# A change to a kernel

A Trainium2 kernel in raw Bass. Each change is traced through the code before it is run; then its result is given, and at the end why.

## The inputs

From the reference program:

~~~python
D_MODEL = 1024
BATCH = 1
SEQ = 256
DEPTH = 2
DEC_BATCH = 8
DEC_SEQ = 1
PAST_LEN = 2048
PAGE_SIZE = 128
EPS = 1e-6
N_EVEN = (DEPTH + 1) // 2
N_ODD = DEPTH // 2
MEM_LEN = 256
X_HEADS = 4
X_HEAD_DIM = D_MODEL // X_HEADS
A_CHUNK = 128
A_HEADS = 8
A_CH = D_MODEL
A_HEAD_DIM = A_CH // A_HEADS
B_INNER = D_MODEL
B_HEAD_DIM = 64
B_HEADS = B_INNER // B_HEAD_DIM
B_GROUPS = 2
B_HPG = B_HEADS // B_GROUPS
B_STATE = 128
B_CONV = 4
B_CONV_DIM = B_INNER + 2 * B_GROUPS * B_STATE
B_CHUNK = 128
IN0 = 2 * A_CH + B_INNER + B_CONV_DIM + B_HEADS
SPLIT0 = [A_CH, 2 * A_CH, 2 * A_CH + B_INNER, 2 * A_CH + B_INNER + B_CONV_DIM]
MIX0 = A_CH + B_INNER
C_KDIM = 128
C_HEADS = D_MODEL // C_KDIM
C_VDIM = D_MODEL // C_HEADS
C_CHUNK = 64
F_DENSE = 2816
N_EXPERTS = 8
TOP_K = 2
F_EXPERT = 3584
kernel_name = 'hybrid_gmlp_ssd_hgrn2_memxattn_step'
~~~

The reference program's inputs, by name, type and shape:

~~~text
x_prompt: float32 [1, 256, 1024]
x_sample: float32 [8, 1, 1024]
mem_prompt: float32 [1, 256, 1024]
cache_mem_k: float32 [2, 8, 256, 4, 256]
cache_mem_v: float32 [2, 8, 256, 4, 256]
state_conv: float32 [1, 8, 3, 1536]
state_ssm: float32 [1, 8, 2, 8, 64, 128]
state_hgrn: float32 [1, 8, 8, 128, 128]
norm_mix_pre: float32 [2, 1024]
norm_mix_post: float32 [2, 1024]
norm_x_pre: float32 [2, 1024]
norm_x_post: float32 [2, 1024]
norm_ffn_pre: float32 [2, 1024]
norm_ffn_post: float32 [2, 1024]
norm_mem: float32 [2, 1024]
xa_wq: float32 [2, 1024, 1024]
xa_wk: float32 [2, 1024, 1024]
xa_wv: float32 [2, 1024, 1024]
xa_wo: float32 [2, 1024, 1024]
ev_w_in: float32 [1, 1024, 4624]
a_ws: float32 [1, 8, 128, 128]
a_bs: float32 [1, 8, 128]
a_ln_g: float32 [1, 1024]
a_ln_b: float32 [1, 1024]
b_conv_w: float32 [1, 4, 1536]
b_conv_b: float32 [1, 1536]
b_dt_bias: float32 [1, 16]
b_a_log: float32 [1, 16]
b_d: float32 [1, 16]
b_norm: float32 [1, 1024]
ev_w_out: float32 [1, 2048, 1024]
ffn_w_gate: float32 [1, 1024, 2816]
ffn_w_up: float32 [1, 1024, 2816]
ffn_w_down: float32 [1, 2816, 1024]
od_w_in: float32 [1, 1024, 4096]
hgrn_lb_logits: float32 [2, 1024]
c_norm: float32 [1, 1024]
od_w_out: float32 [1, 1024, 1024]
moe_router: float32 [1, 1024, 8]
moe_w_gate: float32 [1, 8, 1024, 3584]
moe_w_up: float32 [1, 8, 1024, 3584]
moe_w_down: float32 [1, 8, 3584, 1024]
~~~

## The kernel

This version passes the check below. Parts that the changes do not touch are left out, as marked.

~~~python
from contextlib import ExitStack
import concourse.bass as bass
from concourse import mybir
ALU = mybir.AluOpType
ACT = mybir.ActivationFunctionType
F32 = mybir.dt.float32
F32R = mybir.dt.float32r
U32 = mybir.dt.uint32
I32 = mybir.dt.int32
X = mybir.AxisListType.X
P = 128
D = 1024
DC = D // P
TP = 256
NB = 8
# ... lines 16 to 18 left out
PERS = 28688
ARENA = 40788
MEM = 256
# ... lines 22 to 25 left out
FD = 2816
FC = FD // P
# ... lines 28 to 30 left out
SL = 512
NSL = FE // SL
KB = 4
BLK = KB * SL
# ... lines 35 to 37 left out
QRING = 4
ORDER = [("gate", 0), ("up", 0)]
for _s in range(1, NSL):
    ORDER += [("gate", _s), ("up", _s), ("down", _s - 1)]
ORDER += [("down", NSL - 1)]
QUARTERS = [(kind, s, i) for kind, s in ORDER for i in range(4)]
NQ = len(QUARTERS)
NBLK = NQ // 2
assert NBLK % MRING == 0 and NQ % QRING == 0
LAST = {(kind, s): q for q, (kind, s, i) in enumerate(QUARTERS) if i == 3}
# ... lines 48 to 57 stand in the diff
    h_rows = nc.dram_tensor("h_rows", [T, D], F32, kind="Internal").ap()
    oe_rows = nc.dram_tensor("expert_rows", [(STEPS_MAX + 1) * P, D], F32, kind="Internal").ap()
    with ExitStack() as ctx:
# ... lines 61 to 64 left out
        hid_hi_, hid_lo_ = parts_at("hid_hi", RING * BLK, FC * T), parts_at("hid_lo", RING * BLK + FC * T, FC * T)
# ... lines 66 to 68 left out
        wr_ = ctx.enter_context(nc.sbuf_tensor("weight_parts", [P, QRING, 2, QF], F32R))
        xr_ = ctx.enter_context(nc.sbuf_tensor("token_parts", [P, 4224], F32R))
        ps = ctx.enter_context(nc.psum_tensor("banks", [P, 8, 512], F32))
        made = {}
        def S(name):
            if name not in made:
                made[name] = ctx.enter_context(nc.semaphore(name))
            return made[name]
# ... lines 77 to 89 left out
        HT = split(keep(DC * T), DC)
        MT = split(keep(DC * T), DC)
        keep(DC * MEM)
        ident, ones, triu, tris, mneg, iota = (keep(P) for _ in range(6))
        onehot = split(keep(NB * P, NB), NB)
        head_of = keep(D, SSM_HEADS)
        bsr = ar[32:33, pos[0] - D:pos[0]]
# ... lines 97 to 100 left out
        def gain(kind, layer, c):
            return par[:, kind * 16 + layer * 8 + c:kind * 16 + layer * 8 + c + 1]
# ... lines 103 to 130 left out
        wsT = split(at(PERS + 3 * 2112 + 1024, 1024), DC)
# ... lines 132 to 148 left out
        MG = [split(at(PERS + o_ * 2112, 2048), DC) for o_ in (3, 2)]
# ... lines 150 to 196 left out
        x_hi, x_lo = (split(xr_[:, i * 2112:(i + 1) * 2112], DC) for i in range(2))
# ... lines 198 to 268 left out
        def n_of(name, i=0):
            return first[name] + i
# ... lines 271 to 287 left out
        def bank(n):
            return ps[:, n % 4, :]
# ... lines 290 to 292 left out
        tile_done = S("tile_done")
        part_used = S("block_part_used")
# ... lines 295 to 297 left out
        lo_made = S("dense_lo_made")
        def weights(name, w, tile_w=P, tiles_per=None, koff=0):
            k, n = w.shape
            t = first[name]
            for c0 in range(0, n, SL):
                cols = min(SL, n - c0)
# ... lines 304 to 364 left out
        def quarter_of(q):
            b, half, cols, _, _ = quarters[q]
            raw_q = slot(b % RING)[:, half * 2 * cols:(half + 1) * 2 * cols]
            return raw_q, wr_[:, q % QRING, 0, 0:2 * cols], wr_[:, q % QRING, 1, 0:2 * cols]
# ... lines 369 to 371 left out
        NORMS = [(MIX_PRE, 0, 1), (MIX_POST, 0, 0), (X_PRE, 0, 1), (X_POST, 0, 0), (F_PRE, 0, 1),
# ... lines 373 to 378 left out
        def _(sp):
# ... lines 380 to 395 left out
            for b, (src, kc_, cols, _, _) in enumerate(blocks):
# ... lines 397 to 401 left out
                if b - 2 in kv_last:
                    g_ = kv_last.index(b - 2)
                    l, name, c0 = KV[g_]
                    sp.wait_ge(empty["a"], emptied(n_of(f"kv{g_}", 1))[1])
# ... lines 406 to 419 left out
            with sp.Fori(0, rounds_v) as r:
                with sp.Fori(0, NE) as e:
                    it = sp.snap(r * NE + e)
                    for j in range(NBLK):
                        kind, s, i = QUARTERS[2 * j]
                        sp.wait_ge(S("lo_made"), it * NQ + 2 * j + 2)
# ... lines 426 to 434 left out
        def _(pool):
# ... lines 436 to 459 left out
            g.affine_select(out=head_of, in_=head_of, compare_op=ALU.is_ge, fill=0.0, base=63,
                            pattern=[[-1, D]], channel_multiplier=64).then_inc(S("consts_ready"), 1)
# ... lines 462 to 499 left out
            for l in range(2):
# ... lines 501 to 504 left out
                else:
                    pool.wait_ge(tile_done, done(n_of("out1", 7)))
# ... lines 507 to 509 left out
                def load_cache(j):
# ... lines 511 to 517 left out
                    i, _ = cache_of(l, j)
# ... lines 519 to 529 left out
                if l == 0:
                    pool.wait_ge(S("v_cache_used"), NB)
                    pool.wait_ge(tile_done, done(n_of("xo0", 7)))
# ... lines 533 to 541 left out
                    pool.wait_ge(tile_done, done(n_of("down", 7)))
# ... lines 543 to 579 left out
            pool.wait_ge(tile_done, done(n_of("xo1", 7)))
            g.dma_start(wr, a["moe_router"][0].rearrange("(k p) e -> p k e", p=P)).then_inc(S("router_loaded"), 16)
            g.dma_start(gb, a["norm_ffn_post"][1:2, :].broadcast_to([P, D])).then_inc(S("gb_loaded"), 16)
# ... lines 583 to 628 left out
        def _(pe):
            mm, tr = nc.tensor.matmul, nc.tensor.transpose
            at_block = [0]
            def take(n):
                if n >= 4:
                    who, count = emptied(n - 4)
                    pe.wait_ge(empty[who], count)
                return bank(n)
            def next_block():
# ... lines 638 to 640 left out
                _, kc_, cols, _, _ = blocks[b]
                return split(slot(b % RING)[:, 0:kc_ * cols], kc_)
            def project(name, rhs, kchunks, cols, between=None, norm=None):
                n = n_of(name)
                for c0 in range(0, cols, SL):
                    width = min(SL, cols - c0)
                    nt = (width + P - 1) // P
                    for k0 in range(0, kchunks, KB):
                        w = next_block()
                        ks = min(KB, kchunks - k0)
                        for i in range(nt):
                            m = min(P, width - i * P)
                            b = take(n + i) if k0 == 0 else bank(n + i)
                            for k in range(ks):
                                if norm is not None and c0 == 0 and i == 0:
                                    wait_norm(norm, k0 + k + 1)
                                last = mm(b[0:m, 0:T], w[:, k, i * P:i * P + m], rhs[:, k0 + k, :],
                                          start=(k0 + k == 0), stop=(k0 + k == kchunks - 1))
                            if k0 + ks == kchunks:
                                last.then_inc(tile_done, 1)
                            elif i == nt - 1:
                                last.then_inc(part_used, 1)
                            if between is not None:
                                between()
                    n += nt
            at_quarter = [0]
            def project_split(name, cols, hi_x, lo_x, ready=None, chunks=DC, sums=None, beside=None):
                n = n_of(name)
                for c0 in range(0, cols, SL):
                    width = min(SL, cols - c0)
                    nt = width // P
                    for k0 in range(0, chunks, 2):
                        q = at_quarter[0]
                        at_quarter[0] += 1
                        if sums is not None and c0 == 0 and k0 == 6:
                            square_sum(sums, 4), square_sum(sums, 5), square_sum(sums, 6), square_sum(sums, 7)
                        pe.wait_ge(lo_made, q + 1)
                        _, hi, lo = quarter_of(q)
                        for i in range(nt):
                            b = take(n + i) if k0 == 0 else bank(n + i)
                            for k in range(2):
                                c = k0 + k
                                if ready is not None and c0 == 0 and i == 0:
                                    ready(c)
                                part = slice(k * width + i * P, k * width + (i + 1) * P)
                                mm(b[:, 0:T], hi[:, part], hi_x(c), start=(c == 0), stop=False)
                                mm(b[:, 0:T], hi[:, part], lo_x(c), start=False, stop=False)
                                last = mm(b[:, 0:T], lo[:, part], hi_x(c), start=False, stop=(c == chunks - 1))
                            if k0 + 2 == chunks:
                                last.then_inc(tile_done, 1)
                            elif i == nt - 1:
                                last.then_inc(part_used, 1)
                        if beside is not None:
                            beside()
                        if sums is not None and c0 == 0 and k0 < 4:
                            square_sum(sums, k0), square_sum(sums, k0 + 1)
                        if k0 % KB == 2 or k0 + 2 == chunks:
                            at_block[0] += 1
                    n += nt
            def token_hi(c):
                return x_hi[:, c, :]
            def token_lo(c):
                return x_lo[:, c, :]
            def parts_of(name):
                def ready(c):
                    pe.wait_ge(S("x_lo_made"), PARTS[name] + c + 1)
                return ready
            def project_kv(g, half):
                w = next_block()
                for m in range(2):
                    b = take(n_of(f"kv{g}", m)) if half == 0 else bank(n_of(f"kv{g}", m))
                    for k in range(KB):
                        last = mm(b, MG[KV[g][0]][:, KB * half + k, m * P:(m + 1) * P], w[:, k, :],
                                  start=(half == 0 and k == 0), stop=(half == 1 and k == KB - 1))
                    if half:
# ... lines 716 to 721 stand in the diff
                for src, p_, f_ in items:
                    last = tr(b[0:f_, col:col + p_], src, ident[0:p_, 0:p_])
                    col += p_
                last.then_inc(tile_done, 1)
            def square_sum(k, c):
                pe.wait_ge(S("squares_ready"), DC * k + c + 1)
                sq = MT if NORMS[k][2] else HT
# ... lines 729 to 734 left out
            def wait_norm(k, chunks=DC):
                pe.wait_ge(S("normed"), DC * NORMED.index(k) + chunks)
            pe.wait_ge(S("consts_ready"), 1)
            pe.wait_ge(S("x_loaded"), 32)
            for c in range(DC):
                transposes(n_of("xT", c), [(xin[0:n, g, c * P:(c + 1) * P], n, P)
                                           for g, (_, n) in enumerate(GROUPS)])
# ... lines 742 to 746 left out
            project("xbc", HT, DC, CONV_CH, norm=0)
            pe.wait_ge(S("mem_by_act"), 4)
            for c in range(DC):
                for m in range(2):
                    last = tr(ps[:, 4 + c // 2, (2 * (c % 2) + m) * P:(2 * (c % 2) + m + 1) * P],
# ... lines 752 to 758 stand in the diff
                b = take(n + i)
                for c in range(4):
# ... lines 761 to 764 left out
            for j in range(2):
                for half in range(2):
                    b = take(n)
# ... lines 768 to 771 left out
            b = take(n)
# ... lines 773 to 777 left out
            b = take(n)
# ... lines 779 to 781 left out
            b = take(n_of("cb"))
# ... lines 783 to 790 left out
                for i in range(2):
                    tr(ps[:, 5, (2 * j + i) * 16:(2 * j + i) * 16 + 16], dtr[i][:, j * P:(j + 1) * P], ident[0:16, 0:16])
# ... lines 793 to 799 stand in the diff
                last = mm(b[:, 0:T], ones, V[:, c, :], start=(c == 0), stop=(c == DC - 1))
            last.then_inc(tile_done, 1)
# ... lines 802 to 806 left out
            def csb(i):
                j, hq = i // 4, i % 4
                b = take(n_of(f"csb{i}"))
# ... lines 810 to 828 left out
            def states(j):
                pe.wait_ge(S("xw_ready"), j + 1)
                for g in range(2):
                    b = take(n_st(2 * j + g))
# ... lines 833 to 835 left out
            for i in range(4):
                project_kv(i // 2, i % 2)
# ... lines 838 to 840 left out
            project_kv(2, 0)
            states(1)
            project_kv(2, 1)
# ... lines 844 to 846 left out
            project_kv(3, 0)
            ssd(5)
            project_kv(3, 1)
# ... lines 850 to 852 left out
            for half in range(2):
                b = take(n_of("sfT", half))
# ... lines 855 to 862 left out
            def beside_u():
# ... lines 864 to 869 left out
                if i == 10:
                    pe.wait_ge(S("y_ssd_used"), 8)
                    pe.wait_ge(S("v_squares"), DC)
                    for c in range(DC):
# ... lines 874 to 881 stand in the diff
                for c in range(4):
# ... lines 883 to 889 stand in the diff
                    b = take(n_of("vtm", 2 * j + half))
                    for c in range(4):
# ... lines 892 to 898 stand in the diff
                    last = mm(ps[:, 4 + 2 * g, 0:T], ones, HT[:, 4 * g + c, :], start=(c == 0), stop=(c == 3))
            last.then_inc(S("gate_done"), 1)
            for half in range(2):
                b = take(n_of("avT", half))
# ... lines 903 to 909 left out
            pe.wait_ge(empty["v"], emptied(n_of("wsT", 1))[1])
            for h in range(8):
                b = take(n_of("mixA", h))
                mm(split(b[:, 0:TP], 2), ones[32:33, :], bsr[:, h * P:(h + 1) * P].unsqueeze(1).broadcast_to([1, 2, P]),
                   start=True, stop=False, skip_group_check=True)
                for j in range(2):
                    last = mm(b[:, j * P:(j + 1) * P], v_tm[:, j, h * P:(h + 1) * P], wsT[:, h, :], start=False, stop=(j == 1),
                              skip_group_check=True)
                last.then_inc(tile_done, 1)
            project_split("out0", D, lambda c: x_hi[:, c, :] if c < DC else z_hi[:, c - DC, :],
                          lambda c: x_lo[:, c, :] if c < DC else z_lo[c - DC], parts_of("out0"), 2 * DC)
            square_sums(1)
            def attention(l, k_post, k_pre):
                project_split(f"q{l}", D, token_hi, token_lo, parts_of(f"q{l}"), sums=k_pre)
                pe.wait_ge(empty["v"], emptied(n_of(f"q{l}", 7))[1])
                for half in range(2):
                    b = take(n_of(f"qs{l}", half))
# ... lines 927 to 930 left out
                for c in range(DC):
                    b = take(n_of(f"kT{l}", c))
# ... lines 933 to 943 left out
                for i in range(4):
                    g, hp = i // 2, i % 2
                    b = take(n_of(f"sc{l}", i))
# ... lines 947 to 955 left out
                b = take(n_of(f"sT{l}"))
# ... lines 957 to 961 left out
                for h in range(XH):
                    b = take(n_of(f"pT{l}", h))
# ... lines 964 to 1073 left out
            for h in range(8 + 2):
# ... lines 1075 to 1086 left out
                if h >= 2:
                    b = take(n_of(f"hn{h - 2}"))
                    pe.wait_ge(S("ho_squares"), h)
                    mm(b[:, 0:T], ones, HT[:, h - 2, :], start=True, stop=True).then_inc(tile_done, 1)
# ... lines 1091 to 1153 left out
            with pe.Fori(0, steps_v) as it_:
                it = pe.snap(it_)
                pe.wait_ge(S("xe_ready"), it + 1)
                for q, (kind, s, i) in enumerate(QUARTERS):
                    hi, lo = wr_[:, q % QRING, 0, :], wr_[:, q % QRING, 1, :]
# ... lines 1159 to 1164 left out
                    pe.wait_ge(S("lo_made"), it * NQ + 2 * MRING + q + 1)
                    if kind == "down":
                        for half in range(2):
                            cols = slice(half * 512, (half + 1) * 512)
# ... lines 1169 to 1173 left out
                    else:
                        out = ps[:, 2 * (s % 2) + (kind == "up"), :]
                        for k in range(2):
                            cols = slice(k * SL, (k + 1) * SL)
# ... lines 1178 to 1211 left out
        def _(act):
            f = nc.scalar.activation
            hi_count = [0]
            def make_hi(qs):
                for q in qs:
                    b = quarters[q][0]
                    act.wait_ge(loaded[b % RING], 16 * (b // RING + 1))
                    if q >= QRING:
                        sem, value = quarters[q - QRING][3]
                        act.wait_ge(sem, value)
                    raw_q, hi, _ = quarter_of(q)
                    f(hi, raw_q, ACT.Copy).then_inc(S("dense_hi_made"), 1)
                    hi_count[0] = q + 1
            def first_hi(name):
                make_hi(range(hi_count[0], needed(n_of(name) - 1) + 2))
            def tile(n):
                make_hi(ahead_of(n, hi_count[0], 3))
                act.wait_ge(tile_done, done(n))
                return bank(n)
            def hi_ahead(n, lead=3):
                make_hi(ahead_of(n, hi_count[0], lead))
# ... lines 1233 to 1235 left out
            def copies(name, dsts, view=lambda b: b):
                for i, dst in enumerate(dsts):
                    b = tile(n_of(name, i))
                    f(dst, view(b), ACT.Copy).then_inc(empty["a"], 1)
            def block_out(name):
                for c in range(DC):
                    b = tile(n_of(name, c))
                    f(HT[:, c, :], b[:, 0:T], ACT.Square).then_inc(S("squares_ready"), 1)
                    f(MT[:, c, :], b[:, 0:T], ACT.Copy).then_inc(empty["a"], 1)
            def root(k):
                act.wait_ge(S("square_sums_done"), k + 1)
                f(rs, ps[:, 4, 0:T], ACT.Sqrt, bias=eps_c, scale=1.0 / D).then_inc(S("root_ready"), 1)
            def squares_of_x(k):
                kind, layer, _ = NORMS[k]
                for c in range(DC):
                    act.wait_ge(S("x_updated"), DC * posts.index(k - 1) + c + 1)
                    if k in SPLIT_NORMS:
                        f(x_hi[:, c, :], XT[:, c, :], ACT.Copy, scale=gain(kind, layer, c)).then_inc(S("x_hi_made"), 1)
                    f(MT[:, c, :], XT[:, c, :], ACT.Square).then_inc(S("squares_ready"), 1)
            for c in range(DC):
                b = tile(n_of("xT", c))
                f(MT[:, c, :], b[:, 0:T], ACT.Square).then_inc(S("squares_ready"), 1)
                f(XT[:, c, :], b[:, 0:T], ACT.Copy).then_inc(empty["a"], 1)
            act.wait_ge(S("eps_ready"), 1)
            root(0)
            act.wait_ge(S("lb_diff"), 1)
# ... lines 1262 to 1267 stand in the diff
                f(raws[:, c, 3, :], b[:, TP:T], ACT.Copy).then_inc(empty["a"], 1)
                if c == 3:
# ... lines 1270 to 1273 left out
                    f(mrs[:, 2:4], mrs[:, 0:2], ACT.Sqrt, bias=eps_c, scale=1.0 / D).then_inc(S("mem_by_act"), 1)
                if c == 7:
                    act.wait_ge(S("mem_rs_ready"), 1)
# ... lines 1277 to 1287 stand in the diff
            f(exd[:, 0:8], dtr[1][:, TP:T], ACT.Exp)
            f(exd[:, 8:16], dtr[0][:, TP:T], ACT.Copy).then_inc(S("dt_by_act"), 1)
# ... lines 1290 to 1295 stand in the diff
            copies("tr0", [conv_o[:, i * 512:(i + 1) * 512] for i in range(3)], lambda b: b[0:11, :])
            for i in range(4):
                b = tile(n_of("tr0", 3 + i))
                f(x_tm[:, i // 2, (i % 2) * 512:(i % 2 + 1) * 512], b, ACT.Copy).then_inc(empty["a"], 1)
            b = tile(n_of("tr0", 7))
            f(b_tm.rearrange("p j n -> p (j n)"), b, ACT.Copy).then_inc(empty["a"], 1)
# ... lines 1302 to 1307 stand in the diff
                f(Z[:, c, :], b[:, 0:T], ACT.Silu).then_inc(empty["a"], 1)
            act.wait_ge(S("dec_in"), 1)
# ... lines 1310 to 1318 left out
            def kv_out(g):
# ... lines 1320 to 1323 left out
                copies(f"kv{g}", [kv_tile[:, m, :] for m in range(2)])
# ... lines 1325 to 1333 left out
            def decay(b_):
                act.wait_ge(S(f"state_loaded{b_ % 4}"), 16 * (b_ // 4 + 1))
# ... lines 1336 to 1341 stand in the diff
            for c in range(DC):
                f(v_sq[:, c, :], V[:, c, :], ACT.Square).then_inc(S("v_squares"), 1)
            for c in range(DC):
                b = tile(n_of("u", c))
                f(U[:, c, :], b[:, 0:T], ACT.Gelu_apprx_tanh).then_inc(empty["a"], 1)
# ... lines 1347 to 1353 stand in the diff
            decay(6)
            kv_out(5)
# ... lines 1356 to 1358 left out
                f(V[:, c, :], V[:, c, :], ACT.Identity, bias=par[:, LNB + c:LNB + c + 1]).then_inc(S("v_normed"), 1)
            kv_out(6)
# ... lines 1361 to 1366 stand in the diff
            kv_out(7)
            copies("avT", [av_o[:, i * 512:(i + 1) * 512] for i in range(2)], lambda b: b[0:NB, :])
            first_hi("out0")
            for c in range(DC):
                act.wait_ge(S("ya_ready"), c + 1)
                f(x_hi[:, c, :], U[:, c, :], ACT.Copy).then_inc(S("x_hi_made"), 1)
            act.wait_ge(S("gate_done"), 1)
            for g in range(2):
                f(rsg[:, g, :], ps[:, 4 + 2 * g, 0:T], ACT.Sqrt, bias=eps_c, scale=2.0 / D).then_inc(S("gate_root"), 1)
            make_hi(range(hi_count[0], hi_count[0] + 2))
            for c in range(DC):
                act.wait_ge(S("yb_ready"), c + 1)
                f(z_hi[:, c, :], Z[:, c, :], ACT.Copy).then_inc(S("x_hi_made"), 1)
            block_out("out0")
            def attention(l, k_post, k_pre):
                first_hi(f"q{l}")
                root(k_post)
                squares_of_x(k_pre)
                hi_ahead(n_of(f"q{l}", 0), 2)
                root(k_pre)
                hi_ahead(n_of(f"q{l}", 7))
                copies(f"qs{l}", [q_s[:, i * 512:(i + 1) * 512] for i in range(2)], lambda b: b[0:NB, :])
                copies(f"kT{l}", [KT[:, c, :] for c in range(DC)], lambda b: b[:, 0:MEM])
# ... lines 1390 to 1401 left out
                for c in range(DC):
                    b = tile(n_pv(l, c))
                    f(x_hi[:, c, 0:TP], b[:, 0:TP], ACT.Copy).then_inc(S("x_hi_made"), 1)
                block_out(f"xo{l}")
                if l == 0:
                    first_hi("gate0")
                root(k_pre + 1)
                squares_of_x(k_pre + 2)
                if l == 0:
                    hi_ahead(n_of("gate0", 0), 2)
                root(k_pre + 2)
            attention(0, 1, 2)
            for i, n in enumerate(FGROUPS):
                for j in range(n):
                    hi_ahead(n_of(f"gate{i}", j))
                    activate(gtmp[j], ACT.Silu, f"gate{i}", j)
                for j in range(n):
                    make_hi(ahead_of(n_of(f"up{i}", j), hi_count[0], 3))
                    act.wait_ge(empty["v"], emptied(n_of(f"up{i}", j))[1])
                    f(hid_hi[:, 4 * i + j, :], hid[j], ACT.Copy).then_inc(S("x_hi_made"), 1)
            block_out("down")
            first_hi("f")
            root(5)
            squares_of_x(6)
            hi_ahead(n_of("f", 0), 2)
            root(6)
            for c in range(DC):
                hi_ahead(n_of("f", c))
# ... lines 1430 to 1432 left out
            hi_ahead(n_of("f", 7), 4)
# ... lines 1434 to 1454 left out
            for i in range(4):
                b = tile(n_of("iT", i))
                f(i_tm[:, i // 2, (i % 2) * 512:(i % 2 + 1) * 512], b, ACT.Copy).then_inc(empty["a"], 1)
            for i in range(4):
                b = tile(n_of("kT", i))
                f(kp_tm[:, i // 2, (i % 2) * 512:(i % 2 + 1) * 512], b, ACT.Copy).then_inc(empty["a"], 1)
            act.wait_ge(S("ho_samples"), 1)
            f(HT[:, :, TP:T], E[:, :, TP:T], ACT.Square).then_inc(S("ho_squares"), 1)
            for h in range(8 + 2):
                if h < 8:
                    b = tile(n_of(f"ho{h}"))
                    f(HT[:, h, 0:TP], b[:, 0:TP], ACT.Square).then_inc(S("ho_squares"), 1)
                    f(E[:, h, 0:TP], b[:, 0:TP], ACT.Copy).then_inc(empty["a"], 1)
# ... lines 1468 to 1472 left out
            for h in range(8 + 2):
                if h < 8:
                    f(BC[:, h, :], BC[:, h, :], ACT.Exp, scale=-0.5).then_inc(S("e_ready"), 1)
                if h >= 2:
                    act.wait_ge(S("ho_gated"), h - 1)
                    f(x_hi[:, h - 2, :], E[:, h - 2, :], ACT.Copy).then_inc(S("x_hi_made"), 1)
# ... lines 1479 to 1483 left out
            for i in range(6):
# ... lines 1485 to 1487 left out
                f(h_tok[0:nt, g, half * 512:(half + 1) * 512], b[0:nt, :], ACT.Copy).then_inc(empty["a"], 1)
# ... lines 1489 to 1491 left out
            def tokens_hi():
                for half in range(2):
                    f(xe_hi[:, half * 512:(half + 1) * 512], ps[:, 2 + half, :], ACT.Copy).then_inc(S("xe_hi_made"), 1)
            def copy_oe():
                f(oe[:, 0:512], ps[:, 4, :], ACT.Copy)
                f(oe[:, 512:D], ps[:, 5, :], ACT.Copy).then_inc(S("oe_copied"), 1)
            for g, (t0, nt) in enumerate(GROUPS):
                for half in range(2):
                    act.wait_ge(S("x_tok_done"), 2 * g + half + 1)
                    f(x_tok[0:nt, g, half * 512:(half + 1) * 512], ps[0:nt, half, :], ACT.Copy).then_inc(S("x_tok_ready"), 1)
# ... lines 1502 to 1504 left out
            with act.Fori(0, steps_v) as it_:
                it = act.snap(it_)
                def expert_hi(q):
# ... lines 1508 to 1512 left out
                    f(wr_[:, q % QRING, 0, :], quarter(q), ACT.Copy).then_inc(S("hi_made"), 1)
                for q in range(NQ):
                    event = q - QRING
                    kind, s, i = QUARTERS[event] if event >= 0 else ("", 0, 0)
# ... lines 1517 to 1520 left out
                    if kind == "gate" and i == 3:
                        act.wait_ge(S("quarter_used"), it * NQ + q + 1)
                        f(sg[s % 2], ps[:, 2 * (s % 2), :], ACT.Silu).then_inc(S("silu_done"), 1)
                    if event in TURN:
                        s = TURN[event]
                        act.wait_ge(S("h_transposed"), it * NSL + s + 1)
                        f(hT_hi[s % 2], ps[:, 6, :], ACT.Copy).then_inc(S("hT_hi_made"), 1)
# ... lines 1528 to 1535 left out
            for g, (t0, nt) in enumerate(GROUPS):
# ... lines 1537 to 1539 left out
                f(frs[0:nt, 3 + g:4 + g], frs[0:nt, g:g + 1], ACT.Sqrt, bias=eps_c[0:nt], scale=1.0 / D) \
                    .then_inc(S("y_root"), 1)
        @block.vector
        def _(dve):
# ... lines 1544 to 1550 left out
            lo_count = [0]
            def make_lo(qs):
                for q in qs:
                    raw_q, hi, lo = quarter_of(q)
                    dve.wait_ge(S("dense_hi_made"), q + 1)
                    TT(lo, raw_q, hi.bitcast(F32), ALU.subtract).then_inc(lo_made, 1)
                    lo_count[0] = q + 1
            def first_lo(name):
                make_lo(range(lo_count[0], needed(n_of(name) - 1) + 2))
            def lo_through(name, i, lead=0):
                make_lo(ahead_of(n_of(name, i), lo_count[0], lead))
            def tile(n):
                make_lo(ahead_of(n, lo_count[0], 2))
                dve.wait_ge(tile_done, done(n))
                return bank(n)
            def copied(n):
                make_lo(ahead_of(n, lo_count[0], 2))
                dve.wait_ge(empty["a"], emptied(n)[1])
            def finish_norm(k):
                kind, layer, pre = NORMS[k]
# ... lines 1571 to 1574 left out
                if pre:
                    for c in range(DC):
                        STT(out=HT[:, c, :], in0=XT[:, c, :], scalar=gain(kind, layer, c), in1=rs,
                            op0=ALU.mult, op1=ALU.mult).then_inc(S("normed"), 1)
                else:
                    for c in range(DC + 3):
                        if c < DC:
                            STT(out=MT[:, c, :], in0=MT[:, c, :], scalar=gain(kind, layer, c), in1=rs,
# ... lines 1583 to 1585 left out
                            TT(XT[:, c - 1, :], XT[:, c - 1, :], MT[:, c - 1, :], ALU.add).then_inc(S("x_updated"), 1)
                        if c >= 3 and k + 1 in SPLIT_NORMS:
                            dve.wait_ge(S("x_hi_made"), PARTS[SPLIT_NORMS[k + 1]] + c - 2)
# ... lines 1589 to 1594 stand in the diff
            v.memset(eps_c, EPS).then_inc(S("eps_ready"), 1)
            b = tile(n_of("par"))
            v.tensor_copy(par, b[:, 0:220]).then_inc(empty["v"], 1)
            dve.wait_ge(empty["v"], 1)
            TT(omlb, par[:, LB + 8:LB + 16], par[:, LB:LB + 8], ALU.subtract).then_inc(S("lb_diff"), 1)
# ... lines 1600 to 1605 left out
            for c4 in range(3):
# ... lines 1607 to 1618 left out
                for k in range(4):
                    w = par[:, CW + 12 * k + 4 * c4:CW + 12 * k + 4 * c4 + 4].unsqueeze(2).broadcast_to([P, 4, NB])
                    link(TT(tmp if k else xs, raws[:, 4 * c4:4 * c4 + 4, k, :], w, ALU.mult))
                    if k:
                        ins = TT(xs, xs, tmp, ALU.add)
                        if k < 3:
                            link(ins)
# ... lines 1626 to 1642 stand in the diff
            link(TT(z_, z_, e_, ALU.mult))
            link(TT(z2_, z_, z_, ALU.mult))
# ... lines 1645 to 1655 stand in the diff
            dve.wait_ge(S("xbc_ready"), CC)
            TT(exc[:, :, 8:16], exc[:, :, 8:16], XBC[:, 0:DC, TP:T], ALU.mult).then_inc(S("exc_ready"), 1)
            b = tile(n_of("vmean"))
            for c in range(DC):
                last = STT(out=V[:, c, :], in0=b[:, 0:T], scalar=-1.0 / D, in1=V[:, c, :], op0=ALU.mult, op1=ALU.add)
# ... lines 1661 to 1664 left out
            TT(small[:, 160:192], small[:, 192:224], small[:, 128:160], ALU.subtract).then_inc(S("dec_in"), 1)
# ... lines 1666 to 1670 left out
            def lmat(i):
# ... lines 1672 to 1677 left out
                for h in range(4):
                    last = STT(out=Lm[i % 2][:, h * P:(h + 1) * P], in0=b[:, h * P:(h + 1) * P],
                               scalar=cs[:, j, 4 * hq + h:4 * hq + h + 1], in1=mneg, op0=ALU.subtract, op1=ALU.add)
# ... lines 1681 to 1720 left out
            def sample_state(b_):
                dve.wait_ge(S("bc_spread"), b_ + 1)
                b = ps[:, 4 + 2 * (b_ % 2), :]
                if b_:
                    dve.wait_ge(S("s0_used"), b_)
                for g in range(2):
                    last = TT(t2[:, 4 * g:4 * g + 4, :], b[:, g * P:(g + 1) * P].unsqueeze(1).broadcast_to([P, 4, P]),
                              exc[:, 4 * g:4 * g + 4, 8 + b_:9 + b_].broadcast_to([P, 4, P]), ALU.mult)
                link(last)
                dve.wait_ge(S("s0_decayed"), b_ + 1)
                link(TT(s0[b_ % 4], s0[b_ % 4], t2, ALU.add))
                for g in range(2):
                    last = TT(t2[:, 4 * g:4 * g + 4, :], s0[b_ % 4][:, 4 * g:4 * g + 4, :],
                              b[:, 256 + g * P:256 + (g + 1) * P].unsqueeze(1).broadcast_to([P, 4, P]), ALU.mult)
# ... lines 1735 to 1753 stand in the diff
            link(TT(xs, xs, ysum, ALU.add))
            TT(Z, Z, XBC[:, 0:DC, :], ALU.mult).then_inc(S("yz_ready"), 1)
# ... lines 1756 to 1760 left out
            dve.wait_ge(S("s0_used"), NB)
            link(TT(tmp, V[:, :, TP:T], wb[:, 0:8].unsqueeze(2).broadcast_to([P, DC, NB]), ALU.mult))
# ... lines 1763 to 1771 stand in the diff
                    b = tile(n_of("mixA", h))
                    TT(U[:, h, 0:TP], U[:, h, 0:TP], b[:, 0:TP], ALU.mult).then_inc(empty["v"], 1)
                    dve.wait_ge(empty["v"], emptied(n_of("mixA", h))[1])
                    v.sem_inc(S("ya_ready"), 1)
                if h >= 2:
                    part_lo(x_lo[:, h - 2, :], U[:, h - 2, :], x_hi[:, h - 2, :], "out0", h - 2).then_inc(S("x_lo_made"), 1)
            dve.wait_ge(S("gate_root"), 2)
            link(v.reciprocal(rsg, rsg))
            make_lo(range(lo_count[0], lo_count[0] + 2))
            for c in range(DC + 2):
# ... lines 1782 to 1784 left out
                if c >= 2:
                    part_lo(z_lo[c - 2], Z[:, c - 2, :], z_hi[:, c - 2, :], "out0", DC + c - 2).then_inc(S("x_lo_made"), 1)
            lo_through("out0", 7)
            def attention(l, k_post, k_pre):
                first_lo(f"q{l}")
                finish_norm(k_post)
                lo_through(f"q{l}", 0)
                finish_norm(k_pre)
                for c in range(DC):
                    b = tile(n_of(f"q{l}", c))
                    STT(out=QT[:, c, :], in0=b[:, 0:T], scalar=(D // XH) ** -0.5, in1=rs, op0=ALU.mult, op1=ALU.mult) \
# ... lines 1796 to 1820 left out
                def prompt_probs(i):
# ... lines 1822 to 1824 left out
                    TT(PR[:, g, 2 * hp:2 * hp + 2, :], PR[:, g, 2 * hp:2 * hp + 2, :],
                       sm[:, 2 * i:2 * i + 2].unsqueeze(2).broadcast_to([P, 2, MEM]), ALU.mult).then_inc(S("probs_ready"), 1)
# ... lines 1827 to 1841 left out
                for c in range(DC):
# ... lines 1843 to 1847 left out
                    dve.wait_ge(S("x_hi_made"), PARTS[f"xo{l}"] + c + 1)
# ... lines 1849 to 1857 left out
                TT(x_lo[:, :, TP:T].rearrange("p (h d) b -> p h d b", d=2), o_new,
                   x_hi[:, :, TP:T].bitcast(F32).rearrange("p (h d) b -> p h d b", d=2), ALU.subtract).then_inc(S("o_samples"), 1)
                v.sem_inc(S("x_lo_made"), DC)
# ... lines 1861 to 1868 left out
            for i, n in enumerate(FGROUPS):
                for j in range(n):
                    times_rs(f"gate{i}", j, gtmp[j]).then_inc(empty["v"], 1)
# ... lines 1872 to 1878 left out
                for j in range(n + 1):
# ... lines 1880 to 1883 left out
                    if j:
                        c = 4 * i + j - 1
                        part_lo(hid_lo[:, c, :], hid[j - 1], hid_hi[:, c, :], "down", c).then_inc(S("x_lo_made"), 1)
# ... lines 1887 to 1893 left out
            dve.wait_ge(S("activated"), FC + DC)
# ... lines 1895 to 1909 left out
            dve.wait_ge(S("activated"), FC + 2 * DC)
# ... lines 1911 to 1981 left out
            for h in range(8 + 2):
# ... lines 1983 to 1991 left out
                if h >= 2:
                    part_lo(x_lo[:, h - 2, :], E[:, h - 2, :], x_hi[:, h - 2, :], "out1", h - 2).then_inc(S("x_lo_made"), 1)
# ... lines 1994 to 2047 left out
            v.sem_inc(S("lo_made"), 2 * MRING)
# ... lines 2049 to 2057 left out
            def tokens_lo(made_hi):
                for half in range(2):
                    cols = slice(half * 512, (half + 1) * 512)
# ... lines 2061 to 2091 left out
            with dve.Fori(0, steps_v) as it_:
                it = dve.snap(it_)
                nxt = dve.snap(it + 1)
                for q in range(NQ):
                    event = q - QRING
                    kind, s, i = QUARTERS[event] if event >= 0 else ("", 0, 0)
# ... lines 2098 to 2109 left out
                    if event in TURN:
                        s = TURN[event]
                        dve.wait_ge(S("hT_hi_made"), it * NSL + s + 1)
                        TT(hT_lo[s % 2], ps[:, 6, :], hT_hi[s % 2].bitcast(F32), ALU.subtract).then_inc(S("hT_ready"), 1)
# ... lines 2114 to 2116 left out
                    TT(wr_[:, q % QRING, 1, :], quarter(q), wr_[:, q % QRING, 0, :].bitcast(F32), ALU.subtract) \
                        .then_inc(S("lo_made"), 1)
# ... lines 2119 to 2123 left out
            def whole(g):
# ... lines 2125 to 2166 left out
~~~

## The check

Each version is built for the chip and then run in the instruction-level simulator with its race detector on. The run must end, and the outputs must be finite and agree with the reference within bounds. A version can fail by a data race, a semaphore race, a deadlock, NaN or inf, wrong values, a read of memory that it has not written, or a refusal by the build. The simulator fills memory that was never written with NaN and refuses most reads of bytes that still belong to an earlier tile.

## Change 1, to the kernel above

~~~diff
--- before.py
+++ after.py
@@ -48,10 +48,10 @@
 TURN = {LAST["gate", s + 1] if s + 1 < NSL else LAST["down", NSL - 2] - 2: s for s in range(NSL)}
 PLACES, TOKENS = 12, LAST["up", NSL - 1]
 STEPS_MAX = 3 * NE
-SPLIT = {"out0", "xo0", "down", "out1", "xo1", "q0", "q1", "f", "q", "i", "g"} | {f"{kind}{i}" for kind in ("gate", "up") for i in range(6)}
+SPLIT = {"v", "z", "kv4", "kv5", "kv6", "kv7", "out0", "xo0", "down", "out1", "xo1", "q0", "q1", "f", "q", "i", "g"} | {f"{kind}{i}" for kind in ("gate", "up") for i in range(6)}
 SPLIT_NORMS = {2: "q0", 4: "gate0", 6: "f", 8: "q1"}
 PARTS, _made = {}, 0
-for _name, _n in (("out0", 2 * DC), ("q0", DC), ("xo0", DC), ("gate0", DC), ("down", FC), ("f", DC), ("out1", DC), ("q1", DC), ("xo1", DC)):
+for _name, _n in (("v", DC), ("kv", DC), ("out0", 2 * DC), ("q0", DC), ("xo0", DC), ("gate0", DC), ("down", FC), ("f", DC), ("out1", DC), ("q1", DC), ("xo1", DC)):
     PARTS[_name], _made = _made, _made + _n
 BIG = 1e30
 def program(nc, a, o):
@@ -716,6 +716,27 @@
                         last.then_inc(tile_done, 1)
                     elif m:
                         last.then_inc(part_used, 1)
+            def project_kv_parts(g):
+                for k0 in range(0, DC, 2):
+                    q = at_quarter[0]
+                    at_quarter[0] += 1
+                    pe.wait_ge(lo_made, q + 1)
+                    _, hi, lo = quarter_of(q)
+                    for m in range(2):
+                        b = take(n_of(f"kv{g}", m)) if k0 == 0 else bank(n_of(f"kv{g}", m))
+                        for k in range(2):
+                            c = k0 + k
+                            pe.wait_ge(S("x_lo_made"), PARTS["kv"] + c + 1)
+                            cols, part = slice(m * P, (m + 1) * P), slice(k * SL, (k + 1) * SL)
+                            mm(b, x_hi[:, c, cols], hi[:, part], start=(c == 0), stop=False)
+                            mm(b, x_lo[:, c, cols], hi[:, part], start=False, stop=False)
+                            last = mm(b, x_hi[:, c, cols], lo[:, part], start=False, stop=(c == DC - 1))
+                        if k0 + 2 == DC:
+                            last.then_inc(tile_done, 1)
+                        elif m:
+                            last.then_inc(part_used, 1)
+                    if k0 % KB == 2:
+                        at_block[0] += 1
             def transposes(n, items):
                 b = take(n)
                 col = 0
@@ -752,7 +773,7 @@
                               mem_in[:, m, c * P:(c + 1) * P], ident)
             last.then_inc(S("mem_turned"), 1)
             project("dt", HT, DC, 16)
-            project("v", HT, DC, D)
+            project_split("v", D, token_hi, token_lo, parts_of("v"))
             n = n_of("tr0")
             for i in range(3):
                 pe.wait_ge(S("tail_ready"), 1)
@@ -793,7 +814,7 @@
             for c in range(DC):
                 last = mm(ps[:, 5, 128 + 16 * c:144 + 16 * c], head_of[:, c * P:(c + 1) * P], exd, start=True, stop=True)
             last.then_inc(S("dt_tm_done"), 1)
-            project("z", HT, DC, D)
+            project_split("z", D, token_hi, token_lo)
             b = take(n_of("vmean"))
             pe.wait_ge(empty["a"], emptied(n_of("v", 7))[1])
             for c in range(DC):
@@ -874,8 +895,7 @@
                         last = mm(ps[:, 5, 0:T], ones, v_sq[:, c, :], start=(c == 0), stop=(c == DC - 1))
                     last.then_inc(S("variance_done"), 1)
             project("u", HT, DC, D, beside_u)
-            project_kv(4, 0), project_kv(4, 1)
-            project_kv(5, 0), project_kv(5, 1)
+            project_kv_parts(4), project_kv_parts(5)
             pe.wait_ge(S("ws_loaded"), 16)
             for half in range(2):
                 b = take(n_of("wsT", half))
@@ -883,7 +903,7 @@
                     last = tr(b[:, c * P:(c + 1) * P], ws[:, (4 * half + c) * P:(4 * half + c + 1) * P], ident)
                 last.then_inc(tile_done, 1)
             spread_bc(6)
-            project_kv(6, 0), project_kv(6, 1)
+            project_kv_parts(6)
             pe.wait_ge(S("v_normed"), DC)
             for j in range(2):
                 for half in range(2):
@@ -892,7 +912,7 @@
                         last = tr(b[:, c * P:(c + 1) * P], V[:, 4 * half + c, j * P:(j + 1) * P], ident)
                     last.then_inc(tile_done, 1)
             spread_bc(7)
-            project_kv(7, 0), project_kv(7, 1)
+            project_kv_parts(7)
             for g in range(2):
                 for c in range(4):
                     pe.wait_ge(S("yz_squares"), 4 * g + c + 1)
@@ -1262,6 +1282,9 @@
             f(lb1, omlb, ACT.Sigmoid).then_inc(S("lb_ready"), 1)
             act.wait_ge(S("small_loaded"), 64)
             f(aexp, alog, ACT.Exp).then_inc(S("dt_by_act"), 1)
+            for c in range(DC):
+                act.wait_ge(S("normed"), c + 1)
+                f(x_hi[:, c, :], HT[:, c, :], ACT.Copy).then_inc(S("x_hi_made"), 1)
             for c in range(CC):
                 b = tile(n_of("xbc", c))
                 f(raw[:, c, 3:259], b[:, 0:TP], ACT.Copy)
@@ -1277,11 +1300,13 @@
                     for m in range(2):
                         last = f(mem_in[:, m, :], mem_in[:, m, :], ACT.Copy, scale=mrs[:, m:m + 1])
                     last.then_inc(S("mem_by_act"), 1)
+            first_hi("v")
             act.wait_ge(S("mem_turned"), 1)
             for l in range(2):
                 for c in range(DC):
                     last = f(MG[l][:, c, :], ps[:, 4 + c // 2, (c % 2) * MEM:(c % 2 + 1) * MEM], ACT.Copy, scale=gain(MEM_G, l, c))
             last.then_inc(S("mem_by_act"), 1)
+            make_hi(range(hi_count[0], hi_count[0] + 2))
             act.wait_ge(S("dt_by_dve"), 1)
             f(dtr[3], dtr[3], ACT.Exp, scale=-1.0).then_inc(S("dt_by_act"), 1)
             act.wait_ge(S("dt_by_dve"), 2)
@@ -1290,6 +1315,7 @@
             for c in range(DC):
                 b = tile(n_of("v", c))
                 f(V[:, c, :], b[:, 0:T], ACT.Gelu_apprx_tanh).then_inc(empty["a"], 1)
+            first_hi("z")
             for c in range(CC):
                 act.wait_ge(S("conv_ready"), 1 + c // 4)
                 f(XBC[:, c, :], XBC[:, c, :], ACT.Silu, bias=par[:, CB + c:CB + c + 1]).then_inc(S("xbc_ready"), 1)
@@ -1302,6 +1328,7 @@
             b = tile(n_of("tr0", 8))
             f(bc_s, b[0:NB, :], ACT.Copy).then_inc(empty["a"], 1)
             copies("cb", [CBT.rearrange("p k n -> p (k n)")])
+            make_hi(range(hi_count[0], hi_count[0] + 2))
             act.wait_ge(S("conv_stored"), 32)
             for c in range(DC):
                 b = tile(n_of("z", c))
@@ -1336,6 +1363,8 @@
                 for c in range(DC):
                     last = f(s0[b_ % 4][:, c, :], s0[b_ % 4][:, c, :], ACT.Copy, scale=exc[:, c, b_:b_ + 1])
                 last.then_inc(S("s0_decayed"), 1)
+            for c in range(DC):
+                f(x_hi[:, c, 0:MEM], MG[1][:, c, :], ACT.Copy).then_inc(S("x_hi_made"), 1)
             act.wait_ge(S("exc_ready"), 1)
             decay(0), decay(1)
             act.wait_ge(S("y_ssd_done"), 8)
@@ -1347,7 +1376,9 @@
                 if c == 3:
                     decay(2), decay(3), decay(4)
                 if c == 5:
+                    first_hi("kv4")
                     decay(5)
+            make_hi(range(hi_count[0], hi_count[0] + 2))
             act.wait_ge(S("variance_done"), 1)
             f(rs, ps[:, 5, 0:T], ACT.Sqrt, bias=eps_c, scale=1.0 / D).then_inc(S("v_root"), 1)
             kv_out(4)
@@ -1361,6 +1392,7 @@
             for i in range(4):
                 b = tile(n_of("vtm", i))
                 f(v_tm[:, i // 2, (i % 2) * 512:(i % 2 + 1) * 512], b, ACT.Copy).then_inc(empty["a"], 1)
+            hi_ahead(n_of("kv7", 0), 0)
             act.wait_ge(S("yz_ready"), 1)
             for c in range(DC):
                 f(HT[:, c, :], Z[:, c, :], ACT.Square).then_inc(S("yz_squares"), 1)
@@ -1589,6 +1621,9 @@
                             next_kind, next_layer, _ = NORMS[k + 1]
                             STT(out=x_lo[:, c - 3, :], in0=XT[:, c - 3, :], scalar=gain(next_kind, next_layer, c - 3),
                                 in1=x_hi[:, c - 3, :].bitcast(F32), op0=ALU.mult, op1=ALU.subtract).then_inc(S("x_lo_made"), 1)
+            def part_lo(lo, whole, hi, name, c):
+                dve.wait_ge(S("x_hi_made"), PARTS[name] + c + 1)
+                return TT(lo, whole, hi.bitcast(F32), ALU.subtract)
             def times_rs(name, c, out):
                 b = tile(n_of(name, c))
                 return TT(out, b[:, 0:T], rs, ALU.mult)
@@ -1626,17 +1661,21 @@
                         else:
                             ins.then_inc(S("conv_ready"), 1)
                 if c4 == 0:
+                    for c in range(DC):
+                        part_lo(x_lo[:, c, :], HT[:, c, :], x_hi[:, c, :], "v", c).then_inc(S("x_lo_made"), 1)
                     dve.wait_ge(S("mem_by_act"), 3)
                     v.reciprocal(mrs[:, 0:2], mrs[:, 2:4]).then_inc(S("mem_rs_ready"), 1)
             tail = conv_tail.rearrange("p (c t) -> p c t", c=CC)
             v.tensor_copy(tail[:, :, 0:3], raw[:, :, TP:TP + 3])
             v.tensor_copy(tail[:, :, 3:11], raws[:, :, 3, :]).then_inc(S("tail_ready"), 1)
+            first_lo("v")
             b = tile(n_of("dt"))
             x_, p_, e_, z_, z2_ = dtr[2], dtr[4], dtr[3], dtr[5], dtr[6]
             v.tensor_scalar(x_, b[0:16, 0:T], dtb, None, ALU.add).then_inc(empty["v"], 1)
             dve.wait_ge(empty["v"], emptied(n_of("dt"))[1])
             link(TS(e_, x_, -1.0, None, ALU.mult))
             TT(e_, e_, x_, ALU.max).then_inc(S("dt_by_dve"), 1)
+            make_lo([lo_count[0]])
             dve.wait_ge(S("dt_by_act"), 2)
             link(TS(z_, e_, 2.0, None, ALU.add))
             link(v.reciprocal(z_, z_))
@@ -1645,11 +1684,14 @@
             link(TS(p_, z2_, 1.0 / 17, None, ALU.mult))
             for k in range(7, 0, -1):
                 link(STT(out=p_, in0=p_, scalar=1.0 / (2 * k + 1), in1=z2_, op0=ALU.add, op1=ALU.mult))
+            make_lo([lo_count[0]])
             link(STT(out=p_, in0=p_, scalar=1.0, in1=z_, op0=ALU.add, op1=ALU.mult))
             link(TS(x_, x_, 0.0, None, ALU.max))
             link(STT(out=dtr[0], in0=p_, scalar=2.0, in1=x_, op0=ALU.mult, op1=ALU.add))
             dve.wait_ge(S("dt_by_act"), 1)
             TS(dtr[1], dtr[0], aexp, -1.0, ALU.mult, ALU.mult).then_inc(S("dt_by_dve"), 1)
+            lo_through("v", 7)
+            first_lo("z")
             dve.wait_ge(S("dt_tm_done"), 1)
             v.tensor_copy(small[:, 64:128], ps[:, 5, 0:64]).then_inc(S("dt_by_dve"), 1)
             link(v.tensor_copy(exc.rearrange("p c k -> p (c k)"), ps[:, 5, 128:256]))
@@ -1735,19 +1777,29 @@
                 last.then_inc(S("bc_used"), 1)
                 dve.wait_ge(S("bc_used"), b_ + 1)
                 v.tensor_reduce(ysum[:, :, b_], t2, X, ALU.add).then_inc(S("s0_used"), 1)
-            for b_ in range(6):
+            for c in range(DC):
+                part_lo(x_lo[:, c, 0:MEM], MG[1][:, c, :], x_hi[:, c, 0:MEM], "kv", c).then_inc(S("x_lo_made"), 1)
+            for b_ in range(5):
                 sample_state(b_)
+            first_lo("kv4")
+            sample_state(5)
+            make_lo(range(lo_count[0], lo_count[0] + 2))
             dve.wait_ge(S("v_root"), 1)
             link(v.reciprocal(rs, rs))
             for c in range(DC):
+                if c == 4:
+                    make_lo([lo_count[0]])
                 STT(out=V[:, c, :], in0=V[:, c, :], scalar=par[:, LNG + c:LNG + c + 1], in1=rs, op0=ALU.mult, op1=ALU.mult) \
                     .then_inc(S("v_scaled"), 1)
             for i in range(2):
                 b = tile(n_of("wsT", i))
                 TT(wsT[:, 4 * i:4 * i + 4, :], split(b, 4), triu.unsqueeze(1).broadcast_to([P, 4, P]), ALU.mult) \
                     .then_inc(empty["v"], 1)
-            for b_ in range(6, NB):
-                sample_state(b_)
+            lo_through("wsT", 1, 3)
+            sample_state(6)
+            lo_through("kv6", 1, 3)
+            sample_state(7)
+            lo_through("kv7", 1)
             dve.wait_ge(S("s0_used"), NB)
             xs = XBC[:, 0:DC, TP:T]
             link(TT(xs, xs, dcol.unsqueeze(2).broadcast_to([P, DC, NB]), ALU.mult))
@@ -1763,9 +1815,6 @@
             link(TT(tmp, tmp, wb[:, 8:16].unsqueeze(2).broadcast_to([P, DC, NB]), ALU.add))
             dve.wait_ge(empty["a"], emptied(n_of("u", 7))[1])
             link(TT(U[:, :, TP:T], U[:, :, TP:T], tmp, ALU.mult))
-            def part_lo(lo, whole, hi, name, c):
-                dve.wait_ge(S("x_hi_made"), PARTS[name] + c + 1)
-                return TT(lo, whole, hi.bitcast(F32), ALU.subtract)
             first_lo("out0")
             for h in range(DC + 2):
                 if h < DC:
~~~

### Trace

Step 1. Hunks in order.
- SPLIT gains v, z and kv4 to kv7. PARTS gains "v" and "kv", so out0 moves to offset 16.
- PE: `project_kv_parts` reads x_hi, x_lo and wr_, writes the kv banks, and increments tile_done and part_used.
- PE: v, z and kv4 to kv7 switch to the split form.
- ACT: x_hi from HT before the xbc tiles, and x_hi[:, c, 0:MEM] from MG[1] after z. Several first_hi, make_hi and hi_ahead calls.
- DVE: matching x_lo parts and first_lo, make_lo and lo_through calls. sample_state is regrouped and part_lo is defined earlier.

Step 2. Part counters. PARTS gives v=0, kv=8, out0=16. ACT increments x_hi_made 8 times for v and 8 for kv, then 16 for out0. `part_lo(..., "v", c)` waits for 1 to 8, kv waits for 9 to 16, out0 starts at 17. x_lo_made follows the same counts. z passes no `ready`, but v's last wait on the same PE queue was x_lo_made ≥ 8, and z uses the same parts. The counters agree.

Step 3. Is HT complete when it is split? ACT waits `S("normed"), c + 1` before chunk c. DVE reads HT[c] after x_hi_made ≥ c+1, which follows normed, so its own earlier write is covered by a semaphore chain too. The ACT copies stand before the xbc drain. PE's xbc needs only normed for its inputs, and its fifth tile waits for a drain that ACT reaches after eight copies. No cycle.

Step 4. Can the kv parts overwrite x_hi while z reads it? ACT's new MG[1] loop follows the z drain loop. Its tile(z, 7) waited for done(z7), and matmuls complete in order, so all z reads of x_hi and x_lo are finished. DVE's x_lo writes wait for the ACT instruction behind that point. The next overwrite, out0's x_hi, follows kv_out(7), which waited for kv7. Closed by `act.wait_ge(tile_done, done(n))`.

Step 5. ACT reads MG[1], which ACT itself wrote. Queue order alone does not make that safe. The MG copies read banks 4 to 7, and PE writes `ps[:, 5, ...]` with the dtr transposes before z, so PE has to be behind the MG copies at that point. The wait itself is in left-out lines. If it is there, the z tile waited for by ACT carries the order back. The printed lines show nothing against it.

Step 6. Quarter numbers: v is 0 to 7, z 8 to 15, kv4 16 to 19, kv5 20 to 23, kv6 24 to 27, kv7 28 to 31. The ring holds 4. In `project_kv_parts`, k0=0,2,4 each raise part_used once (m=1), and k0=6 raises tile_done for both tiles. `project_split` has the same form: part_used on the last tile, tile_done per tile at the end. at_block advances at k0=2 and 6, two blocks per kv. The table that pairs quarters with release values is left out. It is shared by name through SPLIT.

Step 7. v, first trips. ACT makes hi 0,1 after xbc, then 2,3 after MG. At c=7 ACT waits for mem_rs_ready. DVE reaches that after its eight v part_lo, whose x_hi was made before xbc. DVE's first_lo waits for hi 0,1, then the dt tile is drained and dt_by_dve 1 given. Lo 2 waits for hi 2, which ACT made before waiting on dt_by_dve. Lo 3 stands before dt_by_dve 2, and hi 3 already exists. PE takes v3 only after dt is emptied, and DVE empties dt after lo 0,1, with no lo 2 in between. Quarters 4 to 7 then go through ACT's tile(v) and DVE's `lo_through("v", 7)`. Hi 4 needs quarter 0 used, which needs lo 0 only. No cycle.

Step 8. z. ACT makes hi 8,9 before the XBC Silu, and DVE makes lo 8,9 before waiting for dt_tm_done. These need quarters 4 and 5 used, both within v. Hi 11,12 follow cb. Who makes lo 10 to 15? `tile(n_of("vmean"))` calls make_lo up to what vmean's place needs, which is past z. Before that DVE waits only for dt_tm_done and xbc_ready, both given ahead of PE's z. ACT's tile(z) makes hi 13 and up as quarters are released. It closes.

Step 9. Could a lead run over into kv4, whose blocks lie behind u and kv0 to kv3? ahead_of is left out. The early tiles of the passing version called it with lead 3 far before out0, so an unlimited lead would have stalled there as well. This leaves uncertainty but no printed fault.

Step 10. kv4. ACT makes hi 16,17 after u tile 5. DVE has finished states 0 to 4 by then or runs towards it: state 4 needs decay(4), given at c=3. ACT's first_hi needs z's quarters released and a block load, not DVE. decay(5) needs state 1's slot, loaded again after s0_used 3. Then lo 16,17 and state 5. Hi 18,19 stand before ACT's wait for variance_done, and DVE takes lo 18,19 before v_root. No cycle.

Step 11. kv5. DVE asks for lo 20 at c=4 of v_scaled. ACT makes hi 20 inside kv_out(4) or kv_out(5), before its loop over v_normed, so it does not wait for v_scaled 5 to 8. Lo 21 to 23 come from DVE's tile(wsT, 0). kv_out(5) waits for kv5, which needs those. DVE reaches them without v_normed. Closed.

Step 12. kv6, kv7. spread_bc(6) stands before kv6 on PE and DVE runs sample_state(6) then `lo_through("kv6", 1, 3)`. For its ring slot, even lo 30 needs only quarter 26 used, within kv6. ACT drains kv6 and vtm. PE reaches spread_bc(7) and DVE runs sample_state(7). Its last lo needs hi 31, and yz_ready comes after that on DVE. ACT's `hi_ahead(n_of("kv7", 0), 0)` stands before its wait for yz_ready, which closes the cycle that would otherwise exist.

Step 13. Does SP's output wait stall a load? At block b it waits for the group ending at b-2. kv5's second block is the one paired with kv4's drain, and ACT may want quarter 22 while entering kv_out(4). If the load stands in lines 397 to 401, ahead of the wait, there is no cycle. Those lines are left out.

Step 14. Operands. x_hi, x_lo, hi and lo are all F32R. The stationary is 128 by 128, the moving 512 wide, the output one bank of 512 fp32. `start=(c == 0)` is set only on the hi·hi term and stop only on the last. The three products match the split form used elsewhere, so values should stay close. MG[1] fits kv4 to kv7 if KV lists layer 1 last. The old form took `MG[KV[g][0]]` and the list is not printed.

Step 15. Whether wr_ or xr_ holds other data before out0 cannot be seen. The only names that the printed lines define in xr_ are x_hi and x_lo.

Step 16. No fault follows from the printed lines. The riskiest new access is the overwrite of x_hi with MG[1] parts, closed by ACT's wait for z7. The riskiest order is quarter 31 against yz_ready, closed by `hi_ahead(n_of("kv7", 0), 0)`. The remaining risk is a deadlock through ahead_of or block loading. The forecast is a pass.

Verdict before the run: it passes the check (chance of passing: 76 in 100).

### Result

The version passed the check. It also gave the right result on a Trainium2 chip.

## Why change 1 passed

A near version deadlocked:

~~~text
DeadlockException: Deadlock detected!
simulate(): machine quiescent with 19 timeline(s) still parked — deadlock:
  core 0 I-11103: parked on SemWait { wait: SyncWait { sync_type: semaphore, id: 215, ant_name: Some("dense_hi_made"), wait_mode: sem_ge_imm, wait_value: Some(32), wait_reg: None }, receive_overhead_ns: 7 }
  core 0 I-159: parked on SemWait { wait: SyncWait { sync_type: semaphore, id: 104, ant_name: Some("dense_lo_made"), wait_mode: sem_ge_imm, wait_value: Some(32), wait_reg: None }, receive_overhead_ns: 0 }
[cut]
~~~

From that version to this one:

~~~diff
--- before.py
+++ after.py
@@ -1393,4 +1393,5 @@
                 b = tile(n_of("vtm", i))
                 f(v_tm[:, i // 2, (i % 2) * 512:(i % 2 + 1) * 512], b, ACT.Copy).then_inc(empty["a"], 1)
+            hi_ahead(n_of("kv7", 0), 0)
             act.wait_ge(S("yz_ready"), 1)
             for c in range(DC):
~~~

The riskiest order is the last quarter of kv7, numbered 31. On DVE, `lo_through("kv7", 1)` stands ahead of the `TT` that increments `yz_ready`. On ACT, `act.wait_ge(S("yz_ready"), 1)` stands ahead of `kv_out(7)`, whose `tile` calls could otherwise make the missing hi part. So hi 31 has to be made before that wait, and `hi_ahead(n_of("kv7", 0), 0)` does it.

The near version lacks only this line. Its message shows a wait for `dense_hi_made` at 32, which fits `dve.wait_ge(S("dense_hi_made"), q + 1)` with q = 31. The wait for `dense_lo_made` at 32 has the value of `pe.wait_ge(lo_made, q + 1)` in `project_kv_parts(7)`, where PE likely waits too, but the low number of I-159 points to SP, whose section is traced first. The engine names are likely, since the printed lines of the message name no engine. ACT parked on `yz_ready` is also likely, because that part is cut. ACT and DVE then wait on each other, and PE waits behind DVE for the lo part; neither ACT nor DVE waits for PE in that cycle. The rule comes from the code: each engine's waits stand in program order, so a producer must not wait, before it has made a part, for a value that its consumer gives only after it has that part.

The operand reuse holds as well. ACT overwrites `x_hi` from `MG[1]` after waiting for z's last tile, and the DVE parts follow `x_hi_made` counts 9 to 16.

The trace in hindsight. Step 12 decided it: it placed hi 31 before the `yz_ready` wait and named the cycle that would otherwise exist. Step 8 is false in "DVE waits only for dt_tm_done and xbc_ready": `first_lo("z")` also waits for `dense_hi_made` before that point. Step 7 is false in "which needs lo 0 only": quarter 0 is released by `part_used` on v's fourth tile, whose `take` also waits until DVE has emptied dt. DVE does that after lo 0 and 1, so the order still closes. Steps 6 to 12 rest on the left-out `ahead_of`, `needed` and release table. Step 5 rests on a left-out wait, step 13 on the loader and step 14 on the order of `KV`. The pass settles those doubts for this version, including step 15's on other users of the buffers; it does not show which unseen line does so.

To carry over. When conversions feeding a matmul are split over two engines in a small ring, check for each cross-engine wait that the producer has already made every part the other engine needs before it can give that semaphore. Trace the last quarter by number.
